# Hybrid block: gated recurrence heads, windowed and dilated attention, gated output projection

A Trainium2 kernel in Tile, and a series of changes to it. Each change is traced through the code, then its result is given.

The input projection multiplies normalised activations, split into an F32R high part and a BF16 low part, by weight pieces that `piece` returns as two F32R tiles, `wh` and `wl`, and a BF16 tile, `wb`; each group of `group_parts` accumulates in `gb` PSUM tiles and a `sink` evacuates it. Eight `hgrn` heads run first, then eight attention pairs, each with a local window of 256 keys and 256 dilated keys per 128-query block, merged into one softmax through `own` and `oth`. `group_parts` is a generator, so projection matmuls of the gate and of the next pair are issued between attention steps. Head outputs go to the DRAM tiles `yD` and are read back for the output projection, which the gated embedding stage follows. No semaphore is written by hand: order comes from accesses to tiles and a few explicit order edges such as `tc.issue_after`, and tags with a fixed number of slots bound how many tiles are live.

## The inputs

The reference program's inputs, by name, type and shape:

~~~text
x: float32 [1, 1024, 2048]
p: float32 [1, 1, 1024, 256]
positions: int32 [1, 1024]
w_in: float32 [1, 2048, 9216]
w_out: float32 [1, 2048, 2048]
g_pre: float32 [1, 2048]
g_post: float32 [1, 2048]
g_hg: float32 [1, 128]
lb_fwd: float32 [2, 1024]
lb_bwd: float32 [2, 1024]
w_pg: float32 [1, 2048, 2048]
w_pp: float32 [1, 256, 2048]
g_ple: float32 [1, 2048]
~~~

## The kernel

This version passes the check below. Parts that the changes do not touch are left out, as marked.

~~~python
import math
from contextlib import ExitStack, nullcontext
from itertools import islice
import numpy as np
import concourse.bass as bass
import concourse.tile as tile
from concourse import mybir
from concourse.masks import make_identity
from concourse._compat import with_exitstack
F32 = mybir.dt.float32
F32R = mybir.dt.float32r
BF16 = mybir.dt.bfloat16
I32 = mybir.dt.int32
AF = mybir.ActivationFunctionType
ALU = mybir.AluOpType
AX = mybir.AxisListType
PSUM = bass.MemoryType.PSUM
DRAM = bass.MemoryType.DRAM
S = 1024
D = 2048
INW = 9216
KT = 16
NEG = -1e30
EPS = 1e-6
PLE = 256
NGB = 4
PRIO = 3000
def sap(t, off, dims):
    return bass.AP(tensor=t.tensor, offset=t.offset + off, ap=[t.ap[0]] + [list(d) for d in dims])
def f32(t):
    return t.bitcast(F32)
def inv_freq():
    return np.array([500000.0 ** (-i / 16) for i in range(0, 16, 2)], np.float32)
class Kern:
    def __init__(self, tc, ctx):
        self.tc = tc
        self.nc = tc.nc
        self.ctx = ctx
        nc = self.nc
        self.cp = ctx.enter_context(tc.tile_pool(name="cp", bufs=1))
        self.wp = ctx.enter_context(tc.tile_pool(name="wp", bufs=3))
        self.ps = ctx.enter_context(tc.tile_pool(name="ps", bufs=1, space=PSUM))
        self.dr = ctx.enter_context(tc.tile_pool(name="dr", bufs=1, space=DRAM))
        self.ident = self.cp.tile([128, 128], F32, name="ident")
        make_identity(nc, self.ident)
        self.rest = None
    def flush(self):
        if self.rest:
            self.rest()
            self.rest = None
    def gb(self):
        return self.ps.tile([128, 512], F32, name="gb", tag="gb", bufs=NGB)
    def wk(self, name, shape=(128, 512)):
        return self.ps.tile(list(shape), F32, name=name, tag="wk", bufs=8 - NGB)
    def piece(self, src, shape, dst=None, prio=True, sub=None):
        nc = self.nc
        with self.tc.high_priority(offset=PRIO) if prio else nullcontext():
            raw = self.wp.tile([128] + shape, F32, name="raw", tag="raw", bufs=3)
            nc.sync.dma_start(raw, src)
            if dst is None:
                wh = self.wp.tile([128] + shape, F32R, name="wh", tag="wh", bufs=3)
                wl = self.wp.tile([128] + shape, F32R, name="wl", tag="wl", bufs=3)
                wb = self.wp.tile([128] + shape, BF16, name="wb", tag="wb", bufs=3)
# ... lines 64 to 68 left out
        return wh, wl, wb
    def group(self, *a):
        for _ in self.group_parts(*a):
            pass
    def group_parts(self, w_in, c0, sink, halves=(0, 1)):
        nc = self.nc
        pb = {hf: self.gb() for hf in halves}
        for p in range(4):
            src = w_in[512 * p:512 * p + 512, c0:c0 + 128].rearrange("(k p) c -> p k c", p=128)
            wh, wl, wb = self.piece(src, [4, 128])
            for hf in halves:
                for k in range(4):
                    kt = 4 * p + k
                    nc.tensor.matmul(pb[hf], wh[:, k], self.uh[hf][:, kt], start=(kt == 0), stop=False)
                    nc.tensor.matmul(pb[hf], wl[:, k], self.uh[hf][:, kt], start=False, stop=False)
            for hf in halves:
                for k in range(4):
                    kt = 4 * p + k
                    mm = nc.tensor.matmul(pb[hf], wb[:, k], self.ul[hf][:, kt], start=False, stop=(kt == KT - 1))
                yield mm
        for hf in halves:
            sink(hf, pb[hf])
    def rstd(self, ss, inv_n, tag):
        nc = self.nc
        n = ss.shape[1]
        m = self.sp.tile([128, n], F32, name=tag + "m")
        r = self.sp.tile([128, n], F32, name=tag + "r")
        t = self.sp.tile([128, n], F32, name=tag + "t")
# ... lines 97 to 104 left out
    def rstd2(self, ss, inv_n, tag):
        nc = self.nc
        V = nc.vector
        n = ss.shape[1]
        m = self.sp.tile([128, n], F32, name=tag + "m")
        r = self.sp.tile([128, n], F32, name=tag + "r")
        t = self.sp.tile([128, n], F32, name=tag + "t")
# ... lines 112 to 124 left out
    def split_evac(self, hi, lo, p):
        nc = self.nc
        a = nc.scalar.copy(hi, p)
        b = nc.vector.tensor_tensor(lo, p, f32(hi), op=ALU.subtract)
        return a, b
    def prenorm(self, x, g_pre, pool, tiles):
        nc = self.nc
        for t in tiles:
            xt = pool.tile([128, D], F32, name="xt", tag="xt", bufs=5)
            nc.sync.dma_start(xt, x[128 * t:128 * t + 128, :])
            if t == 0:
                self.gpre = pool.tile([128, D], F32, name="gpre", tag="gpre", bufs=1)
                nc.sync.dma_start(self.gpre, g_pre[0:1, :].to_broadcast([128, D]))
            jk = pool.tile([128, D], BF16, name="xj", tag="xj", bufs=1)
            ss = self.sp.tile([128, 1], F32, name="xss")
# ... lines 140 to 149 left out
    def hg_consts(self, lbs, g_hg):
        nc = self.nc
        V = nc.vector
# ... lines 153 to 161 left out
        for B in (1, 2, 4, 8):
            a = cp.tile([128, 32], I32, name=f"hgm{B}")
# ... lines 164 to 168 left out
        self.hlo = cp.tile([128, 32], I32, name="hglo")
        V.tensor_scalar(self.hlo, x, 16, None, op0=ALU.is_lt)
        self.lb = cp.tile([128, 2, 8], F32, name="lb")
        self.omlb = cp.tile([128, 2, 8], F32, name="omlb")
        for d, src in enumerate(lbs):
            t = self.sp.tile([128, 2, 8], F32, name="lbt")
            nc.scalar.dma_start(t, src.rearrange("r (h p) -> p r h", p=128))
            m = self.sp.tile([128, 8], F32, name="lbm")
# ... lines 177 to 179 left out
            e = self.sp.tile([128, 2, 8], F32, name="lbe")
# ... lines 181 to 185 left out
        self.ghg = cp.tile([128, 1], F32, name="ghg")
        nc.scalar.dma_start(self.ghg, g_hg.rearrange("o p -> p o"))
    def h2i(self, name):
        return self.sp.tile([128, 32], I32, name=name, bufs=1)
    def h2(self, name):
        return self.big.tile([128, 512], F32, name=name, tag="h2", bufs=5)
    def gate_evac(self, dst, src):
        nc = self.nc
        sg = self.h2("sg")
        nc.scalar.activation(sg, src, AF.Sigmoid)
        nc.vector.tensor_tensor(dst, src, sg, op=ALU.mult)
    def hgrn(self, w_in, h, vsrc, yout):
        nc = self.nc
        V = nc.vector
        big = self.big
        ident = self.ident
        F2 = big.tile([128, 2, S], F32, name="F2", tag="F2", bufs=1)
        vt = big.tile([128, 8, 128], F32, name="hvt", tag="hvt", bufs=1)
        nc.sync.dma_start(vt, vsrc.rearrange("(c p) e -> p c e", p=128))
        def sink_f(d):
            def f(hf, p):
                dst = F2[:, d, 512 * hf:512 * hf + 512]
                nc.scalar.activation(dst, p, AF.Sigmoid)
                V.tensor_scalar(dst, dst, self.omlb[:, d, h:h + 1], self.lb[:, d, h:h + 1], op0=ALU.mult, op1=ALU.add)
            return f
# ... lines 211 to 214 left out
        q = big.tile([128, S], F32, name="hq", tag="hq", bufs=1)
        self.group(w_in, base, lambda hf, p: self.gate_evac(q[:, 512 * hf:512 * hf + 512], p))
        X = big.tile([128, S], F32, name="X", tag="X", bufs=2)
        O = big.tile([128, S], F32, name="O", tag="O", bufs=1)
        Q2 = big.tile([128, 2, S], F32, name="Q2", tag="Q2", bufs=1)
        KD = big.tile([128, S], F32, name="KD", tag="KD", bufs=1)
        TB = big.tile([128, 2032], F32, name="TB", tag="ht", bufs=1)
# ... lines 222 to 229 left out
        T = f2
        n = S
        toff = 0
        acc = big.tile([128, 8, 32], F32, name="hacc", tag="hacc", bufs=1)
        pa = [self.wk("pa", (128, 4, 128)) for _ in range(2)]
        def low(dst, lf, rf):
            for c in range(8):
                for r in range(4):
                    o = 128 * c + 32 * r
                    nc.tensor.matmul(dst(c, r), lf(o), rf(o), start=True, stop=True)
        pt = self.wk("pl", (128, 2, 8, 32))
        low(lambda c, r: pt[32 * r:32 * r + 32, 0, c, :], lambda o: KD[:, o:o + 32], lambda o: q[:, o:o + 32])
        B = 1
        slot = 1
        TT = lambda o, i, t: V.tensor_tensor(o, i, t, op=ALU.mult)
        while B < 128:
# ... lines 246 to 273 left out
            Xn = big.tile([128, S], F32, name="X", tag="X", bufs=2)
# ... lines 275 to 290 left out
            X = Xn
# ... lines 292 to 297 left out
            T = tn
            n = nb
            B *= 2
        ATT = big.tile([128, 8, 128], F32, name="ATT", tag="KD", bufs=1)
# ... lines 302 to 306 left out
        def tr(src, name, tag, eng):
            dst = big.tile([128, 8, 128], F32, name=name, tag=tag, bufs=1)
            for hf in range(2):
                p = self.wk("ptr", (128, 4, 128))
                for c in range(4):
                    o = (4 * hf + c) * 128
                    nc.tensor.transpose(p[:, c], src[:, o:o + 128], ident)
                eng(dst[:, 4 * hf:4 * hf + 4], p)
            return dst
        kt = [tr(X, "hk0", "hq", nc.scalar.copy), None]
        kt[1] = tr(O, "hk1", "hv", V.tensor_copy)
        ST = []
        for d in range(2):
            st = big.tile([128, 8, 128], F32, name="hst", tag="X", bufs=2)
# ... lines 321 to 334 left out
        gt = big.tile([128, S], F32, name="hgt", tag="gt", bufs=1)
        self.group(w_in, base + 4096, lambda hf, p: self.gate_evac(gt[:, 512 * hf:512 * hf + 512], p))
        ss = self.sp.tile([128, 8], F32, name="hss")
# ... lines 338 to 354 left out
        for hf in range(2):
            on = self.h2("hon")
            ons.append(on)
            V.tensor_tensor(on.rearrange("p (a b) -> p a b", a=4), po[hf],
                                   rs[:, 4 * hf:4 * hf + 4, None].to_broadcast([128, 4, 128]), op=ALU.mult)
        def finish():
            for hf in range(2):
                p2 = self.wk("po2")
                for i in range(4):
                    nc.tensor.transpose(p2[:, 128 * i:128 * i + 128], ons[hf][:, 128 * i:128 * i + 128], ident)
                yt = self.h2("hyt")
                V.scalar_tensor_tensor(yt, p2, self.ghg, gt[:, 512 * hf:512 * hf + 512], op0=ALU.mult, op1=ALU.mult)
                nc.sync.dma_start(yout[:, 512 * hf:512 * hf + 512], yt)
        self.rest = finish
    def att_consts(self, positions):
        nc = self.nc
        V = nc.vector
# ... lines 372 to 374 left out
        def ts(name, src, s1, op0, s2=None, op1=None, dt=I32):
            t = sp.tile([128, 1], dt, name=name, bufs=1)
            V.tensor_scalar(t, src, s1, s2, op0=op0, **({} if op1 is None else {"op1": op1}))
            return t
        p_i = sp.tile([128, 1], I32, name="api", bufs=1)
        nc.gpsimd.iota(p_i, pattern=[[0, 1]], base=0, channel_multiplier=1)
        b = ts("ab", p_i, 31, ALU.bitwise_and)
        rho = ts("arho", p_i, 5, ALU.arith_shift_right)
        tl = ts("atl", b, 4, ALU.mult)
        V.tensor_tensor(tl, tl, rho, op=ALU.add)
        pf = sp.tile([128, 1], F32, name="apf", bufs=1)
        V.tensor_copy(pf, p_i)
        tf = sp.tile([128, 1], F32, name="atf", bufs=1)
        V.tensor_copy(tf, tl)
        MK = big.tile([128, 768], F32, name="amask")
        e = self.h2("ae").bitcast(I32)[:, :384]
        nc.gpsimd.iota(e, pattern=[[1, 384]], base=-128, channel_multiplier=0)
        d = self.h2("ad")[:, :384]
        V.tensor_scalar(d, e, pf, None, op0=ALU.subtract)
        V.tensor_copy(e, d)
        V.tensor_scalar(e, e, 3, None, op0=ALU.bitwise_and)
        c2 = self.h2("ac2")[:, :384]
        V.tensor_scalar(c2, e, 0, None, op0=ALU.is_equal)
        V.tensor_tensor(d, d, d, op=ALU.mult)
        V.tensor_scalar(d, d, 64.0 * 64.0, None, op0=ALU.is_le)
        m = MK[:, :384]
        V.tensor_tensor(m, d, c2, op=ALU.mult)
        V.tensor_tensor(d, d, c2, op=ALU.max)
        V.tensor_scalar(d, d, NEG, -NEG, op0=ALU.mult, op1=ALU.add)
        V.scalar_tensor_tensor(m, m, -math.log(2.0), d, op0=ALU.mult, op1=ALU.add)
        e2 = self.h2("ae2").bitcast(I32)[:, :384]
        nc.gpsimd.iota(e2.rearrange("p (r c) -> p r c", r=4), pattern=[[1, 4], [4, 96]], base=-128, channel_multiplier=0)
        m = MK[:, 384:]
        V.tensor_scalar(m, e2, tf, None, op0=ALU.subtract)
        V.tensor_tensor(m, m, m, op=ALU.mult)
        V.tensor_scalar(m, m, 64.0 * 64.0, None, op0=ALU.is_le)
        V.tensor_scalar(m, m, NEG, -NEG, op0=ALU.mult, op1=ALU.add)
        self.MK = MK
        r64 = ts("ar64", p_i, 63, ALU.bitwise_and)
        j8 = ts("aj8", p_i, 7, ALU.bitwise_and)
        inv = sp.tile([128, 1], F32, name="ainv", bufs=1)
        V.memset(inv, 0.0)
        for j, f in enumerate(inv_freq()):
            mm = ts("am", j8, j, ALU.is_equal, dt=F32)
            V.scalar_tensor_tensor(inv, mm, float(f), inv, op0=ALU.mult, op1=ALU.add)
        rot = ts("arot", r64, 16, ALU.is_lt, dt=F32)
        nrot = ts("anrot", rot, -1.0, ALU.mult, 1.0, ALU.add, dt=F32)
        sg = ts("asg", r64, 8, ALU.is_lt, -4.0, ALU.mult, dt=F32)
        V.tensor_scalar(sg, sg, 2.0, None, op0=ALU.add)
        V.tensor_tensor(sg, sg, rot, op=ALU.mult)
        self.RC = big.tile([128, S], F32, name="acos")
        self.RS = big.tile([128, S], F32, name="asin")
        MAG = 12582912.0
        for hf in range(2):
            sl = slice(512 * hf, 512 * hf + 512)
            a = self.h2("aang")
            n = self.h2("an")
            nh = self.h2("anh")
            pi = nh.bitcast(I32)
            nc.scalar.dma_start(pi, positions[0:1, sl].to_broadcast([128, 512]))
            V.tensor_copy(a, pi)
            V.tensor_scalar(a, a, inv, None, op0=ALU.mult)
            V.tensor_scalar(n, a, 1.0 / (2 * math.pi), MAG, op0=ALU.mult, op1=ALU.add)
            V.tensor_scalar(n, n, MAG, None, op0=ALU.subtract)
            V.tensor_scalar(nh, n, 1.0 / 2048, MAG, op0=ALU.mult, op1=ALU.add)
            V.tensor_scalar(nh, nh, MAG, 2048.0, op0=ALU.subtract, op1=ALU.mult)
            V.tensor_tensor(n, n, nh, op=ALU.subtract)
            rem = 2 * math.pi
            for i in range(4):
# ... lines 444 to 452 left out
            RC = self.RC[:, sl]
            RS = self.RS[:, sl]
            nc.scalar.activation(RC, a, AF.Sin, scale=0.5)
            V.scalar_tensor_tensor(n, a, -1.0, a, op0=ALU.mult, op1=ALU.max)
            V.tensor_scalar(n, n, -0.5, math.pi / 2, op0=ALU.mult, op1=ALU.add)
            nc.scalar.activation(RS, n, AF.Sin)
            V.tensor_tensor(RS, RS, RC, op=ALU.mult)
            V.tensor_scalar(RS, RS, sg, None, op0=ALU.mult)
            V.tensor_tensor(RC, RC, RC, op=ALU.mult)
            V.tensor_scalar(RC, RC, -2.0, 1.0, op0=ALU.mult, op1=ALU.add)
            V.tensor_scalar(RC, RC, rot, nrot, op0=ALU.mult, op1=ALU.add)
        self.part = [big.tile([128, 512], F32, name=f"apart{i}") for i in range(2)]
        for t in self.part:
            nc.gpsimd.memset(t, 0.0)
        self.npart = 0
    def rope_evac(self, is_q, hf, src, fin):
        nc = self.nc
        sl = slice(512 * hf, 512 * hf + 512)
        raw = self.h2("araw")
        sc = -0.125 if is_q else 1.0
        nc.scalar.activation(raw, src, AF.Copy, scale=sc)
        pt = self.part[self.npart % 2]
        self.npart += 1
        for o in (0, 64):
            nc.sync.dma_start(pt[o:o + 8, :], raw[o + 8:o + 16, :])
            nc.sync.dma_start(pt[o + 8:o + 16, :], raw[o:o + 8, :])
        pr = self.h2("apr")
        nc.gpsimd.tensor_tensor(pr, pt, self.RS[:, sl], op=ALU.mult)
        nc.vector.tensor_tensor(raw, raw, self.RC[:, sl], op=ALU.mult)
        fin(raw, pr)
    def after(self, inst, mark):
        self.tc.add_manual_dep(inst.ins, mark.ins.name, mybir.DependencyInfo(mybir.DependencyClass.NoSync, mybir.DependencyReason.DATA),
                               reason="issue order")
    @staticmethod
    def wstart(i):
        return 0 if i == 0 else (768 if i == 7 else 128 * i - 64)
    class Pair:
        def __init__(self, K, w_in, hp, vsrc, yout):
            self.K, self.w_in, self.hp, self.vsrc, self.yout = K, w_in, hp, vsrc, yout
            self.nat = (slice(0, 64), slice(64, 128))
            self.qn = {}
            self.sm = {}
            self.fac = {}
        def keys(self):
            K, nat = self.K, self.nat
            nc = K.nc
            V = nc.vector
            self.KS = [K.big.tile([128, 2, S], BF16, name=f"ak{i}", tag=t, bufs=n)
                       for i, (t, n) in enumerate((("X", 2), ("X", 2), ("O", 1)))]
            def sink(hf, p):
                def fin(a, b):
                    kn = K.h2("akn")
                    V.tensor_tensor(kn.rearrange("p (r c) -> p c r", r=4), a.rearrange("p (c r) -> p c r", r=4),
                                    b.rearrange("p (c r) -> p c r", r=4), op=ALU.add)
                    a = kn
                    for s in range(3):
                        for h in range(2):
                            n, m = nat[h], nat[1 - h]
                            ks = self.KS[s][:, h].rearrange("p (r c) -> p r c", r=4)[:, :, 128 * hf:128 * hf + 128]
                            kd = ks[n]
                            an = a[n].rearrange("p (r c) -> p r c", r=4)
                            if s < 2:
                                nc.scalar.copy(kd, an)
                                V.tensor_tensor(an, an, kd, op=ALU.subtract)
                                nc.sync.dma_start(ks[m], kd)
                                if s == 0:
                                    nc.sync.dma_start(self.KS[2][m, h].rearrange("p (r c) -> p r c", r=4)[:, :, 128 * hf:128 * hf + 128], kd)
                            else:
                                V.tensor_copy(kd, an)
                K.rope_evac(False, hf, p, fin)
            return K.group_parts(self.w_in, 1024 + 128 * self.hp, sink)
        def queries(self):
            K = self.K
            def sink(hf, p):
                def fin(a, b):
                    self.qn[hf] = K.h2("aq")
                    K.nc.vector.tensor_tensor(self.qn[hf].rearrange("p (r i b) -> p i b r", i=4, r=4),
                                              a.rearrange("p (i b r) -> p i b r", i=4, r=4),
                                              b.rearrange("p (i b r) -> p i b r", i=4, r=4), op=ALU.add)
                K.rope_evac(True, hf, p, fin)
            return K.group_parts(self.w_in, 128 * self.hp, sink)
        def q_half(self, hf):
            K, nat = self.K, self.nat
            nc = K.nc
            V = nc.vector
            q = self.qn[hf]
            QT = K.big.tile([128, 2, 2, 512], BF16, name="aqt", tag="hv", bufs=1)
            self.QT = QT
            for c in range(2):
                cs = slice(256 * c, 256 * c + 256)
                for h in range(2):
                    n = nat[h]
                    qd = QT[n, h, :, cs]
                    nc.scalar.copy(qd, q[n, None, cs].to_broadcast([64, 2, 256]))
                    V.tensor_tensor(q[n, cs], q[n, cs], QT[n, h, 0, cs], op=ALU.subtract)
                t = K.big.tile([128, 2, 256], BF16, name="aq23", tag="hacc", bufs=1)
                nc.scalar.copy(t[:, 0], q[:, cs])
                V.tensor_tensor(t[:, 1], q[:, cs], t[:, 0], op=ALU.subtract)
                for h in range(2):
                    nc.sync.dma_start(QT[nat[1 - h], h, :, cs], t[nat[h]])
        def loads(self):
            K, vsrc = self.K, self.vsrc
            nc = K.nc
            self.vn = K.big.tile([128, 8, 2, 128], F32, name="avn", tag="ht", bufs=1)
            self.vc = K.big.tile([128, 4, 2, 128], F32, name="avc", tag="hvt", bufs=1)
            for k in range(2):
                nc.sync.dma_start(self.vc[:, :, k], vsrc[512 * k:512 * k + 512, :].rearrange("(p r) e -> p r e", r=4))
            row = vsrc.ap[0][0]
            for i0, st, n in ((0, 7, 2), (1, 1, 6)):
                t0 = K.wstart(i0)
                step = (K.wstart(i0 + st) - t0) * row
                for r in range(4):
                    src = bass.AP(tensor=vsrc.tensor, offset=vsrc.offset + (t0 + r) * row, ap=[[4 * row, 64], [step, n], [1, 128]])
                    nc.sync.dma_start(self.vn[64 * (r % 2):64 * (r % 2) + 64, i0:i0 + st * (n - 1) + 1:st, r // 2], src)
            self.yt = K.big.tile([128, S], F32, name="ayt", tag="gt", bufs=1)
        def scores(self, hf, fill):
            K, KS, QT = self.K, self.KS, self.QT
            nc = K.nc
            V = nc.vector
            sm = [K.big.tile([128, 2, 4, 256], F32, name=f"asm{h}", tag=("F2", "Q2")[h], bufs=1) for h in range(2)]
            own = K.sp.tile([128, 2, 2, 2, 4], F32, name="aown", bufs=1)
            oth = K.sp.tile([128, 2, 2, 2, 4], F32, name="aoth", bufs=1)
            for u, (loc, i) in enumerate(((0, 0), (0, 1), (1, 0), (0, 2), (1, 1), (0, 3), (1, 2), (1, 3))):
                w0 = K.wstart(4 * hf + i)
                sc = K.wk("asc")
                if loc:
                    ql = K.big.tile([128, 4, 4, 32], BF16, name="aql", tag="aql", bufs=3)
                    src = QT.rearrange("p h s (r i b) -> p (h s) r i b", i=4, r=4)[:, :, :, i]
                    (nc.gpsimd.tensor_copy if i % 2 else nc.scalar.copy)(ql, src)
                for h in range(2):
                    for s, sq in ((0, 0), (1, 0), (2, 1)):
                        if loc:
                            st = ql[:, 2 * h + sq].rearrange("p r b -> p (r b)")
                            mv = KS[s][:, h].rearrange("p (r c) -> p r c", r=4)[:, :, w0 // 4:w0 // 4 + 64]
                        else:
                            st = QT[:, h, sq, 128 * i:128 * i + 128]
                            mv = KS[s][:, h, 256 * i:256 * i + 256]
                        nc.tensor.matmul(sc[:, 256 * h:256 * h + 256], st, mv, start=(h == 0 and s == 0),
                                         stop=(s == 2), skip_group_check=True)
                if loc:
                    ms = (w0 - 128 * (4 * hf + i)) // 4 + 32
                    mk = K.MK[:, 384:].rearrange("p (r c) -> p r c", r=4)[:, :, ms:ms + 64]
                else:
                    mk = K.MK[:, 128 - 128 * hf:384 - 128 * hf].rearrange("p (r c) -> p r c", r=4)
                for h in range(2):
                    d = sm[h][:, loc, i]
                    V.tensor_tensor_reduce(out=d.rearrange("p (r c) -> p r c", r=4),
                                           in0=sc[:, 256 * h:256 * h + 256].rearrange("p (r c) -> p r c", r=4), in1=mk, scale=1.0,
                                           scalar=3.0e38, op0=ALU.add, op1=ALU.min, accum_out=own[:, 0, loc, h, i:i + 1])
                    nc.scalar.activation(d, d, AF.Exp, scale=-1.0, bias=own[:, 0, loc, h, i:i + 1],
                                         accum_out=own[:, 1, loc, h, i:i + 1])
                if u % 2:
                    next(fill, None)
            for x in range(4):
                for y in range(4):
                    o = oth[32 * x:32 * x + 32].rearrange("p s l h i -> p (s l h) i")[:, :, y]
                    w = own[32 * y:32 * y + 32].rearrange("p s l h i -> p (s l h) i")[:, :, x]
                    V.tensor_copy(o, w)
            m = K.sp.tile([128, 2, 2, 4], F32, name="afm", bufs=1)
            e = K.sp.tile([128, 2, 2, 2, 4], F32, name="afe", bufs=1)
            for l in range(2):
                V.tensor_tensor(m[:, l], own[:, 0, l], oth[:, 0, 1 - l], op=ALU.min)
                V.tensor_tensor(e[:, 1, l], m[:, l], oth[:, 0, 1 - l], op=ALU.subtract)
            V.tensor_tensor(e[:, 0], m, own[:, 0], op=ALU.subtract)
            nc.scalar.activation(e, e, AF.Exp)
            V.tensor_tensor(own[:, 1], own[:, 1], e[:, 0], op=ALU.mult)
            for l in range(2):
                V.tensor_tensor(e[:, 1, l], e[:, 1, l], oth[:, 1, 1 - l], op=ALU.mult)
            V.tensor_tensor(m, own[:, 1], e[:, 1], op=ALU.add)
            V.reciprocal(m, m)
            V.tensor_tensor(m, m, e[:, 0], op=ALU.mult)
            self.sm[hf] = sm
            self.fac[hf] = m
        def values(self, hf):
            K, vn, vc, yt = self.K, self.vn, self.vc, self.yt
            nc = K.nc
            V = nc.vector
            sm, f = self.sm.pop(hf), self.fac.pop(hf)
            o = K.wk("ao")
            ov = o.rearrange("p (i r b) -> p i r b", i=4, r=4)
            steps = [(l, i) for i in range(4) for l in range(2)]
            pt = {}
            def turn(n):
                l, i = steps[n]
                p = K.wk("apt", (128, 2, 2, 128))
                for h in range(2):
                    d = sm[h][:, l, i]
                    if h:
                        nc.scalar.activation(d, d, AF.Copy, scale=f[:, l, h, i:i + 1])
                    else:
                        V.tensor_scalar(d, d, f[:, l, h, i:i + 1], None, op0=ALU.mult)
                    for c in range(2):
                        nc.tensor.transpose(p[:, h, c], d[:, 128 * c:128 * c + 128], K.ident)
                if n % 2 == 0:
                    pt[n // 2] = K.big.tile([128, 2, 2, 2, 128], F32, name="aPT", tag=("KD", "hq")[n // 2 % 2], bufs=1)
                (nc.scalar.copy if n % 2 else V.tensor_copy)(pt[n // 2][:, n % 2], p)
            def use(n):
                l, i = steps[n]
                P = pt[n // 2][:, n % 2]
                for c in range(2):
                    for h in range(2):
                        hs = slice(64 * h, 64 * h + 64)
                        if l:
                            nc.tensor.matmul(o[hs, 128 * i:128 * i + 128], vn[:, 4 * hf + i, c, hs], P[:, h, c],
                                             start=False, stop=(n == 7 and c == 1), skip_group_check=True)
                        else:
                            nc.tensor.matmul(ov[hs, :, i, :], vc[:, i, c, hs], P[:, h, c].rearrange("p (i b) -> p i b", i=4),
                                             start=(n == 0 and c == 0), stop=False, skip_group_check=True)
            for n in range(10):
                if n < 8:
                    turn(n)
                if n >= 2:
                    use(n - 2)
            nc.scalar.copy(yt[:, 512 * hf:512 * hf + 512].rearrange("p (i b r) -> p i r b", i=4, r=4), ov)
        def gate(self):
            K = self.K
            nc = K.nc
            def sink(hf, p):
                sl = slice(512 * hf, 512 * hf + 512)
                sg = K.h2("sg")
                nc.scalar.activation(sg, p, AF.Sigmoid)
                nc.vector.tensor_tensor(sg, p, sg, op=ALU.mult)
                nc.gpsimd.tensor_tensor(sg, sg, self.yt[:, sl], op=ALU.mult)
                nc.sync.dma_start(self.yout[:, sl], sg)
            return K.group_parts(self.w_in, 3072 + 128 * self.hp, sink)
@with_exitstack
def tile_hybrid(ctx, tc, x, p, positions, w_in, w_out, g_pre, g_post, g_hg, lb_fwd, lb_bwd, w_pg, w_pp, g_ple, out):
    nc = tc.nc
    K = Kern(tc, ctx)
    x2 = x[0]
    out2 = out[0]
    w_in = w_in[0]
    w_out = w_out[0]
    w_pg = w_pg[0]
    w_pp = w_pp[0]
    pin = p[0, 0]
    yD = [K.dr.tile([128, S], F32, name=f"yD{i}") for i in range(16)]
    hD = K.dr.tile([4, 128, D], F32, name="hD")
    up = ctx.enter_context(tc.tile_pool(name="up", bufs=1))
    K.sp = ctx.enter_context(tc.tile_pool(name="sp", bufs=4))
    def halves(name):
        return ([up.tile([128, KT, 512], F32R, name=f"{name}h{i}", tag=f"h{i}") for i in range(2)],
                [up.tile([128, KT, 512], BF16, name=f"{name}l{i}", tag=f"l{i}") for i in range(2)])
    K.uh, K.ul = halves("u")
    V = nc.vector
    vD = [K.dr.tile([S, 512], F32, name=f"vD{i}") for i in range(4)]
    def v_group(cg, toks, pool):
        c0 = (2048, 2560, 7168, 7680)[cg]
        pb = {t: (K.gb() if t < NGB else K.wk("vb")) for t in toks}
        for k in range(KT):
            wh, wl, wb = K.piece(w_in[128 * k:128 * k + 128, c0:c0 + 512], [512], prio=False,
                                 sub=V if len(toks) == 2 and k % 2 else None)
            for t in toks:
                hi = K.uh[t // 4][:, k, 128 * (t % 4):128 * (t % 4) + 128]
                nc.tensor.matmul(pb[t], hi, wh, start=(k == 0), stop=False)
                nc.tensor.matmul(pb[t], hi, wl, start=False, stop=False)
            for t in toks:
                lo = K.ul[t // 4][:, k, 128 * (t % 4):128 * (t % 4) + 128]
                nc.tensor.matmul(pb[t], lo, wb, start=False, stop=(k == KT - 1))
        for t in toks:
            vo = pool.tile([128, 512], F32, name="vo", tag="vo", bufs=3)
            (nc.scalar.copy if t % 2 else V.tensor_copy)(vo, pb[t])
            nc.sync.dma_start(vD[cg][128 * t:128 * t + 128, :], vo)
    with tc.tile_pool(name="p0", bufs=1) as p0:
        warm = K.sp.tile([128, 1], F32, name="warm", bufs=1)
# ... lines 718 to 729 left out
    with tc.tile_pool(name="big", bufs=1) as big:
        K.big = big
        for h in range(8):
            K.hgrn(w_in, h, vD[2 + h // 4][:, 128 * (h % 4):128 * (h % 4) + 128], yD[8 + h])
            if h == 0:
                with tc.issue_after(late[0].ins), tc.issue_after(late[1].ins):
                    K.att_consts(positions)
        heads = [K.Pair(K, w_in, hp, vD[hp // 4][:, 128 * (hp % 4):128 * (hp % 4) + 128], yD[hp]) for hp in range(8)]
        def run(parts, n=8):
            for _ in range(n):
                next(parts, None)
        run(heads[0].queries(), 9)
        K.flush()
        run(heads[0].keys(), 9)
        heads[0].q_half(0)
        for n, a in enumerate(heads):
            b = heads[n + 1] if n < 7 else None
            a.loads()
            g = a.gate()
            if n == 0:
                run(g, 4)
            a.scores(0, g)
            bq = b.queries() if b else iter(())
            run(bq, 4)
            if n == 7:
                run(g, 2)
            a.q_half(1)
            a.values(0)
            a.scores(1, bq if b else islice(g, 2))
            run(bq)
            if b:
                run(b.keys(), 9)
                b.q_half(0)
            a.values(1)
            run(g)
    fin = ctx.enter_context(tc.tile_pool(name="fin", bufs=1))
    Y = [fin.tile([128, 4, D], F32, name=f"Y{i}", tag=f"Y{i}") for i in range(2)]
    yss = [fin.tile([128, 4, 4], F32, name=f"yss{i}") for i in range(2)]
    gss = [fin.tile([128, 4, 4], F32, name=f"gss{i}") for i in range(2)]
    korder = list(range(8, 16)) + list(range(8))
    def s2(name):
        return fin.tile([128, 512], F32, name=name, tag="s2", bufs=3)
    def g2(src, cs):
        t = fin.tile([128, 512], F32, name="g2", tag="g2", bufs=2)
        nc.sync.dma_start(t, src[0:1, cs].to_broadcast([128, 512]))
        return t
    def chunk(q):
        return slice(512 * q, 512 * q + 512)
    def half_tiles(name, hf):
        return (up.tile([128, KT, 512], F32R, name=f"{name}h{hf}", tag=f"h{hf}"),
                up.tile([128, KT, 512], BF16, name=f"{name}l{hf}", tag=f"l{hf}"))
    yT = [half_tiles("y", hf) for hf in range(2)]
    def y_load(hf, k):
        hi, lo = yT[hf]
        with tc.high_priority(offset=PRIO):
            raw = K.wp.tile([128, 512], F32, name="raw", tag="raw", bufs=3)
            nc.sync.dma_start(raw, yD[k][:, chunk(hf)])
            nc.scalar.copy(hi[:, k], raw)
            V.tensor_tensor(lo[:, k], raw, f32(hi[:, k]), op=ALU.subtract)
    def gemm(w, act, order, c0, sink, tail, bank, pre=None, get=None):
        toks = range(4)
        hi, lo = act
# ... lines 792 to 794 left out
        def high(t, k, pc, first):
            a = hi[:, k, 128 * t:128 * t + 128]
            nc.tensor.matmul(pb[t], a, pc[0], start=first, stop=False)
            nc.tensor.matmul(pb[t], a, pc[1], start=False, stop=False)
        def low(t, k, pc, last):
            nc.tensor.matmul(pb[t], lo[:, k, 128 * t:128 * t + 128], pc[2], start=False, stop=last)
        for j, k in enumerate(order):
            if pre:
                pre(j, k)
# ... lines 804 to 811 left out
        for t in toks:
            for i, (k, pc) in enumerate(pcs):
                high(t, k, pc, n == tail and i == 0)
            for i, (k, pc) in enumerate(pcs):
                low(t, k, pc, i == len(pcs) - 1)
            sink(t, pb[t])
    def junk_square(src, acc):
        jk = fin.tile([128, 512], BF16, name="jk", tag="jk", bufs=1)
        nc.scalar.activation(jk, src, AF.Square, accum_out=acc)
    def y_phase(hf, hook):
        for cg in range(4):
            def sink(t, p):
                dst = Y[hf][:, t, chunk(cg)]
                V.tensor_copy(dst, p)
                junk_square(dst, yss[hf][:, t, cg:cg + 1])
            gemm(w_out, yT[hf], korder, 512 * cg, sink, 1, K.gb, lambda j, k: hook(cg, j, k))
    def h_rstd(hf):
        ss = K.sp.tile([128, 4], F32, name="yst")
        V.tensor_reduce(ss, yss[hf], axis=AX.X, op=ALU.add)
        return K.rstd2(ss, 1.0 / D, "y")
# ... lines 832 to 863 left out
    def e_load(hf, dst):
        tc.keep_in_program_order(nc.sync.dma_start(dst, pin[512 * hf:512 * hf + 512, :].rearrange("(t p) c -> p t c", p=128)))
        eT[hf] = (dst, fin.tile([128, 2, 512], F32R, name="eh", tag="eh"), fin.tile([128, 2, 512], BF16, name="el", tag="el"))
    def e_unit(hf, t):
        src, eh, el = eT[hf]
        pp = K.wk("pp", (128, 2, 128))
        for k in range(2):
            nc.tensor.transpose(pp[:, k], src[:, t, 128 * k:128 * k + 128], K.ident)
        K.split_evac(eh[:, :, 128 * t:128 * t + 128], el[:, :, 128 * t:128 * t + 128], pp)
    def e_phase(hf, G, cg):
        def sink(t, p):
            (V.tensor_copy if t % 2 else nc.scalar.copy)(G[:, t, chunk(cg)], p)
        gemm(w_pp, eT[hf][1:], [0, 1], 512 * cg, sink, 1, lambda: K.wk("pe"))
    def g_phase(hf, G, hook, fin_t=None, get=None, tail=1):
        for cg in range(4):
# ... lines 879 to 882 left out
            gq = g2(g_ple, cs)
            def sink(t, p):
                gt = G[:, t, cs]
                sg = s2("sg")
                a = nc.scalar.activation(sg, p, AF.Sigmoid)
                b = V.tensor_tensor(gt, sg, gt, op=ALU.mult)
                junk_square(gt, gss[hf][:, t, cg:cg + 1])
                nc.gpsimd.tensor_tensor(gt, gt, gq, op=ALU.mult)
                if cg == 3 and fin_t:
                    if t:
                        fin_t(t - 1, a, b)
                    if t == 3:
                        fin_t(t)
            gemm(w_pg, hT[hf], list(range(16)), 512 * cg, sink, tail if cg == 3 else 1, K.gb,
                 lambda j, k: hook(cg, j), get if cg == 3 else None)
    YL = [*range(6, 47, 3), 46, 47]
    def yhook0(cg, j, k):
        if cg == 0:
            y_load(0, k)
        else:
            n = 16 * (cg - 1) + j
            if n in YL:
                y_load(1, korder[YL.index(n)])
# ... lines 906 to 908 left out
    def every3(f, ext={}, off=0):
        def hook(cg, j, k=None):
            n = 16 * cg + j
            if n % 3 == off and n // 3 < 17:
                f(n // 3)
            if n in ext:
                ext[n]()
        return hook
    def e_hooks(hf, dst, n0, n1):
        ext = {n1 + t: (lambda t=t: e_unit(hf, t)) for t in range(4)}
        ext[n0] = lambda: e_load(hf, dst)
        return ext
# ... lines 921 to 926 left out
    gs = K.sp.tile([128, 4], F32, name="gst4")
    V.tensor_reduce(gs, gss[0], axis=AX.X, op=ALU.add)
    rg = K.rstd2(gs, 1.0 / D, "y")
    G1 = up.tile([128, 4, D], F32, name="G1", tag="h0")
    def final0(u):
        if u > 15:
            return
        t, q = divmod(u, 4)
        qs = chunk(q)
        ht = s2("hr")
        tc.keep_in_program_order(nc.sync.dma_start(ht, hD[t, :, qs]))
        V.scalar_tensor_tensor(G0[:, t, qs], G0[:, t, qs], rg[:, t:t + 1], ht, op0=ALU.mult, op1=ALU.add)
        nc.scalar.dma_start(out2[128 * t:128 * t + 128, qs], G0[:, t, qs])
    wx = fin.tile([128, 2, 8, 512], F32R, name="wx", tag="Y0")
    wxb = up.tile([128, 8, 512], BF16, name="wxb", tag="l0")
    def getx(j):
        return (wx[:, 0, j - 8], wx[:, 1, j - 8], wxb[:, j - 8]) if j >= 8 else None
    def fin1(t, a=None, b=None):
        ss = K.sp.tile([128, 1], F32, name="gst")
# ... lines 946 to 962 left out
_INS = ['x', 'p', 'positions', 'w_in', 'w_out', 'g_pre', 'g_post', 'g_hg', 'lb_fwd', 'lb_bwd', 'w_pg', 'w_pp', 'g_ple']
_OUTS = [((1, 1024, 2048), 'float32')]
def kernel(**inputs):
# ... lines 966 to 972 left out
    for name in _INS:
        a = _np.ascontiguousarray(inputs[name])
        arrays[f"in_{name}_dram"] = a
        args.append(nc.dram_tensor(f"in_{name}_dram", a.shape, _mybir.dt.from_np(a.dtype), kind="ExternalInput").ap())
    for i, (shape, dtype) in enumerate(_OUTS):
        dt = _mybir.dt.from_np(_np.dtype(dtype))
        args.append(nc.dram_tensor(f"out_{i}_dram", shape, dt, kind="ExternalOutput").ap())
# ... lines 980 to 985 left out
~~~

## The check

Each version is built for the chip and then run in the instruction-level simulator with its race detector on. The run must end, and the outputs must be finite and agree with the reference within bounds. A version can fail by a data race (a PSUM bank conflict among them), a semaphore race, a deadlock, NaN or inf, wrong values, a read of memory that it has not written, or a refusal by the build. The simulator fills memory that was never written with NaN and refuses most reads of bytes that still belong to an earlier tile. Tile gives a tile its slot at its first write; tiles of one tag take their slots in the order in which the code first writes them, while other ready work may be reordered; a deadlock over slots is found when the kernel is built.

## Change 1, to the kernel above

This one passes the check and is taken as given; some later changes start from it.

~~~diff
--- before.py
+++ after.py
@@ -403,7 +403,7 @@
         V.tensor_scalar(d, d, NEG, -NEG, op0=ALU.mult, op1=ALU.add)
         V.scalar_tensor_tensor(m, m, -math.log(2.0), d, op0=ALU.mult, op1=ALU.add)
         e2 = self.h2("ae2").bitcast(I32)[:, :384]
-        nc.gpsimd.iota(e2.rearrange("p (r c) -> p r c", r=4), pattern=[[1, 4], [4, 96]], base=-128, channel_multiplier=0)
+        nc.gpsimd.iota(e2, pattern=[[1, 384]], base=-128, channel_multiplier=0)
         m = MK[:, 384:]
         V.tensor_scalar(m, e2, tf, None, op0=ALU.subtract)
         V.tensor_tensor(m, m, m, op=ALU.mult)
@@ -483,6 +483,7 @@
     def after(self, inst, mark):
         self.tc.add_manual_dep(inst.ins, mark.ins.name, mybir.DependencyInfo(mybir.DependencyClass.NoSync, mybir.DependencyReason.DATA),
                                reason="issue order")
+    starts = [0, 128] + [128 * j - 64 for j in range(1, 8)] + [768, 896]
     @staticmethod
     def wstart(i):
         return 0 if i == 0 else (768 if i == 7 else 128 * i - 64)
@@ -501,24 +502,20 @@
                        for i, (t, n) in enumerate((("X", 2), ("X", 2), ("O", 1)))]
             def sink(hf, p):
                 def fin(a, b):
-                    kn = K.h2("akn")
-                    V.tensor_tensor(kn.rearrange("p (r c) -> p c r", r=4), a.rearrange("p (c r) -> p c r", r=4),
-                                    b.rearrange("p (c r) -> p c r", r=4), op=ALU.add)
-                    a = kn
+                    sl = slice(512 * hf, 512 * hf + 512)
+                    V.tensor_tensor(a, a, b, op=ALU.add)
                     for s in range(3):
                         for h in range(2):
                             n, m = nat[h], nat[1 - h]
-                            ks = self.KS[s][:, h].rearrange("p (r c) -> p r c", r=4)[:, :, 128 * hf:128 * hf + 128]
-                            kd = ks[n]
-                            an = a[n].rearrange("p (r c) -> p r c", r=4)
+                            kd = self.KS[s][n, h, sl]
                             if s < 2:
-                                nc.scalar.copy(kd, an)
-                                V.tensor_tensor(an, an, kd, op=ALU.subtract)
-                                nc.sync.dma_start(ks[m], kd)
+                                nc.scalar.copy(kd, a[n])
+                                V.tensor_tensor(a[n], a[n], kd, op=ALU.subtract)
+                                nc.sync.dma_start(self.KS[s][m, h, sl], kd)
                                 if s == 0:
-                                    nc.sync.dma_start(self.KS[2][m, h].rearrange("p (r c) -> p r c", r=4)[:, :, 128 * hf:128 * hf + 128], kd)
+                                    nc.sync.dma_start(self.KS[2][m, h, sl], kd)
                             else:
-                                V.tensor_copy(kd, an)
+                                V.tensor_copy(kd, a[n])
                 K.rope_evac(False, hf, p, fin)
             return K.group_parts(self.w_in, 1024 + 128 * self.hp, sink)
         def queries(self):
@@ -553,17 +550,13 @@
         def loads(self):
             K, vsrc = self.K, self.vsrc
             nc = K.nc
-            self.vn = K.big.tile([128, 8, 2, 128], F32, name="avn", tag="ht", bufs=1)
+            self.vn = K.big.tile([128, 11, 128], F32, name="avn", tag="ht", bufs=1)
             self.vc = K.big.tile([128, 4, 2, 128], F32, name="avc", tag="hvt", bufs=1)
             for k in range(2):
                 nc.sync.dma_start(self.vc[:, :, k], vsrc[512 * k:512 * k + 512, :].rearrange("(p r) e -> p r e", r=4))
-            row = vsrc.ap[0][0]
-            for i0, st, n in ((0, 7, 2), (1, 1, 6)):
-                t0 = K.wstart(i0)
-                step = (K.wstart(i0 + st) - t0) * row
-                for r in range(4):
-                    src = bass.AP(tensor=vsrc.tensor, offset=vsrc.offset + (t0 + r) * row, ap=[[4 * row, 64], [step, n], [1, 128]])
-                    nc.sync.dma_start(self.vn[64 * (r % 2):64 * (r % 2) + 64, i0:i0 + st * (n - 1) + 1:st, r // 2], src)
+            for i0, n in ((0, 2), (2, 7), (9, 2)):
+                t0 = K.starts[i0]
+                nc.sync.dma_start(self.vn[:, i0:i0 + n], vsrc[t0:t0 + 128 * n, :].rearrange("(c p) e -> p c e", p=128))
             self.yt = K.big.tile([128, S], F32, name="ayt", tag="gt", bufs=1)
         def scores(self, hf, fill):
             K, KS, QT = self.K, self.KS, self.QT
@@ -583,21 +576,16 @@
                     for s, sq in ((0, 0), (1, 0), (2, 1)):
                         if loc:
                             st = ql[:, 2 * h + sq].rearrange("p r b -> p (r b)")
-                            mv = KS[s][:, h].rearrange("p (r c) -> p r c", r=4)[:, :, w0 // 4:w0 // 4 + 64]
+                            mv = KS[s][:, h, w0:w0 + 256]
                         else:
                             st = QT[:, h, sq, 128 * i:128 * i + 128]
-                            mv = KS[s][:, h, 256 * i:256 * i + 256]
+                            mv = KS[s][:, h, i::4]
                         nc.tensor.matmul(sc[:, 256 * h:256 * h + 256], st, mv, start=(h == 0 and s == 0),
                                          stop=(s == 2), skip_group_check=True)
-                if loc:
-                    ms = (w0 - 128 * (4 * hf + i)) // 4 + 32
-                    mk = K.MK[:, 384:].rearrange("p (r c) -> p r c", r=4)[:, :, ms:ms + 64]
-                else:
-                    mk = K.MK[:, 128 - 128 * hf:384 - 128 * hf].rearrange("p (r c) -> p r c", r=4)
+                ms = 384 + (w0 - 128 * (4 * hf + i) + 128) if loc else 128 - 128 * hf
                 for h in range(2):
                     d = sm[h][:, loc, i]
-                    V.tensor_tensor_reduce(out=d.rearrange("p (r c) -> p r c", r=4),
-                                           in0=sc[:, 256 * h:256 * h + 256].rearrange("p (r c) -> p r c", r=4), in1=mk, scale=1.0,
+                    V.tensor_tensor_reduce(out=d, in0=sc[:, 256 * h:256 * h + 256], in1=K.MK[:, ms:ms + 256], scale=1.0,
                                            scalar=3.0e38, op0=ALU.add, op1=ALU.min, accum_out=own[:, 0, loc, h, i:i + 1])
                     nc.scalar.activation(d, d, AF.Exp, scale=-1.0, bias=own[:, 0, loc, h, i:i + 1],
                                          accum_out=own[:, 1, loc, h, i:i + 1])
@@ -653,7 +641,8 @@
                     for h in range(2):
                         hs = slice(64 * h, 64 * h + 64)
                         if l:
-                            nc.tensor.matmul(o[hs, 128 * i:128 * i + 128], vn[:, 4 * hf + i, c, hs], P[:, h, c],
+                            t = K.starts.index(K.wstart(4 * hf + i) + 128 * c)
+                            nc.tensor.matmul(o[hs, 128 * i:128 * i + 128], vn[:, t, hs], P[:, h, c],
                                              start=False, stop=(n == 7 and c == 1), skip_group_check=True)
                         else:
                             nc.tensor.matmul(ov[hs, :, i, :], vc[:, i, c, hs], P[:, h, c].rearrange("p (i b) -> p i b", i=4),
~~~

## Change 2, on top of change 1

~~~diff
--- before.py
+++ after.py
@@ -1,6 +1,5 @@
 import math
 from contextlib import ExitStack, nullcontext
-from itertools import islice
 import numpy as np
 import concourse.bass as bass
 import concourse.tile as tile
@@ -493,6 +492,7 @@
             self.nat = (slice(0, 64), slice(64, 128))
             self.qn = {}
             self.sm = {}
+            self.sg = {}
             self.fac = {}
         def keys(self):
             K, nat = self.K, self.nat
@@ -517,7 +517,7 @@
                             else:
                                 V.tensor_copy(kd, a[n])
                 K.rope_evac(False, hf, p, fin)
-            return K.group_parts(self.w_in, 1024 + 128 * self.hp, sink)
+            K.group(self.w_in, 1024 + 128 * self.hp, sink)
         def queries(self):
             K = self.K
             def sink(hf, p):
@@ -527,7 +527,7 @@
                                               a.rearrange("p (i b r) -> p i b r", i=4, r=4),
                                               b.rearrange("p (i b r) -> p i b r", i=4, r=4), op=ALU.add)
                 K.rope_evac(True, hf, p, fin)
-            return K.group_parts(self.w_in, 128 * self.hp, sink)
+            K.group(self.w_in, 128 * self.hp, sink)
         def q_half(self, hf):
             K, nat = self.K, self.nat
             nc = K.nc
@@ -558,14 +558,14 @@
                 t0 = K.starts[i0]
                 nc.sync.dma_start(self.vn[:, i0:i0 + n], vsrc[t0:t0 + 128 * n, :].rearrange("(c p) e -> p c e", p=128))
             self.yt = K.big.tile([128, S], F32, name="ayt", tag="gt", bufs=1)
-        def scores(self, hf, fill):
+        def scores(self, hf):
             K, KS, QT = self.K, self.KS, self.QT
             nc = K.nc
             V = nc.vector
             sm = [K.big.tile([128, 2, 4, 256], F32, name=f"asm{h}", tag=("F2", "Q2")[h], bufs=1) for h in range(2)]
             own = K.sp.tile([128, 2, 2, 2, 4], F32, name="aown", bufs=1)
             oth = K.sp.tile([128, 2, 2, 2, 4], F32, name="aoth", bufs=1)
-            for u, (loc, i) in enumerate(((0, 0), (0, 1), (1, 0), (0, 2), (1, 1), (0, 3), (1, 2), (1, 3))):
+            for loc, i in ((0, 0), (0, 1), (1, 0), (0, 2), (1, 1), (0, 3), (1, 2), (1, 3)):
                 w0 = K.wstart(4 * hf + i)
                 sc = K.wk("asc")
                 if loc:
@@ -589,8 +589,6 @@
                                            scalar=3.0e38, op0=ALU.add, op1=ALU.min, accum_out=own[:, 0, loc, h, i:i + 1])
                     nc.scalar.activation(d, d, AF.Exp, scale=-1.0, bias=own[:, 0, loc, h, i:i + 1],
                                          accum_out=own[:, 1, loc, h, i:i + 1])
-                if u % 2:
-                    next(fill, None)
             for x in range(4):
                 for y in range(4):
                     o = oth[32 * x:32 * x + 32].rearrange("p s l h i -> p (s l h) i")[:, :, y]
@@ -625,10 +623,7 @@
                 p = K.wk("apt", (128, 2, 2, 128))
                 for h in range(2):
                     d = sm[h][:, l, i]
-                    if h:
-                        nc.scalar.activation(d, d, AF.Copy, scale=f[:, l, h, i:i + 1])
-                    else:
-                        V.tensor_scalar(d, d, f[:, l, h, i:i + 1], None, op0=ALU.mult)
+                    V.tensor_scalar(d, d, f[:, l, h, i:i + 1], None, op0=ALU.mult)
                     for c in range(2):
                         nc.tensor.transpose(p[:, h, c], d[:, 128 * c:128 * c + 128], K.ident)
                 if n % 2 == 0:
@@ -653,17 +648,18 @@
                 if n >= 2:
                     use(n - 2)
             nc.scalar.copy(yt[:, 512 * hf:512 * hf + 512].rearrange("p (i b r) -> p i r b", i=4, r=4), ov)
-        def gate(self):
+            sl = slice(512 * hf, 512 * hf + 512)
+            sg = self.sg.pop(hf)
+            nc.gpsimd.tensor_tensor(sg, sg, yt[:, sl], op=ALU.mult)
+            nc.sync.dma_start(self.yout[:, sl], sg)
+        def gate(self, half):
             K = self.K
-            nc = K.nc
             def sink(hf, p):
-                sl = slice(512 * hf, 512 * hf + 512)
                 sg = K.h2("sg")
-                nc.scalar.activation(sg, p, AF.Sigmoid)
-                nc.vector.tensor_tensor(sg, p, sg, op=ALU.mult)
-                nc.gpsimd.tensor_tensor(sg, sg, self.yt[:, sl], op=ALU.mult)
-                nc.sync.dma_start(self.yout[:, sl], sg)
-            return K.group_parts(self.w_in, 3072 + 128 * self.hp, sink)
+                self.sg[hf] = sg
+                K.nc.scalar.activation(sg, p, AF.Sigmoid)
+                K.nc.vector.tensor_tensor(sg, p, sg, op=ALU.mult)
+            K.group(self.w_in, 3072 + 128 * self.hp, sink, (half,))
 @with_exitstack
 def tile_hybrid(ctx, tc, x, p, positions, w_in, w_out, g_pre, g_post, g_hg, lb_fwd, lb_bwd, w_pg, w_pp, g_ple, out):
     nc = tc.nc
@@ -724,33 +720,22 @@
                 with tc.issue_after(late[0].ins), tc.issue_after(late[1].ins):
                     K.att_consts(positions)
         heads = [K.Pair(K, w_in, hp, vD[hp // 4][:, 128 * (hp % 4):128 * (hp % 4) + 128], yD[hp]) for hp in range(8)]
-        def run(parts, n=8):
-            for _ in range(n):
-                next(parts, None)
-        run(heads[0].queries(), 9)
+        heads[0].keys()
         K.flush()
-        run(heads[0].keys(), 9)
-        heads[0].q_half(0)
+        heads[0].queries()
         for n, a in enumerate(heads):
-            b = heads[n + 1] if n < 7 else None
             a.loads()
-            g = a.gate()
-            if n == 0:
-                run(g, 4)
-            a.scores(0, g)
-            bq = b.queries() if b else iter(())
-            run(bq, 4)
-            if n == 7:
-                run(g, 2)
+            a.q_half(0)
+            a.scores(0)
+            a.gate(0)
+            a.values(0)
             a.q_half(1)
-            a.values(0)
-            a.scores(1, bq if b else islice(g, 2))
-            run(bq)
-            if b:
-                run(b.keys(), 9)
-                b.q_half(0)
+            a.scores(1)
+            if n < 7:
+                heads[n + 1].keys()
+                heads[n + 1].queries()
+            a.gate(1)
             a.values(1)
-            run(g)
     fin = ctx.enter_context(tc.tile_pool(name="fin", bufs=1))
     Y = [fin.tile([128, 4, D], F32, name=f"Y{i}", tag=f"Y{i}") for i in range(2)]
     yss = [fin.tile([128, 4, 4], F32, name=f"yss{i}") for i in range(2)]
~~~

This change replaces the interleaved part generators with whole `group` calls, computes the gate per half into `self.sg`, and moves the multiplication by `yt` into `values`. Two things are to be checked: whether the five `h2` slots serve the held `qn`, `sg` and `ons` tiles and the rope temporaries without a circular wait, and whether each `self.sg[hf]` is written before `values(hf)` pops it.

Tag `h2` has five slots, and a tile waits only on tiles whose readers come earlier in the code if fewer than five are held for later. In `heads[0].keys()` two `ons` tiles are held for `K.flush()`; `araw` and `apr` make four, the second `araw` takes the fifth slot, and the second `apr` needs a tile of the first sink, whose readers all precede it. In `queries()` the peak is the first `aq` with `araw`, `apr` and the second `aq`: four. At `a.gate(1)` the next pair's two `qn` tiles and `sg` make three; at `a.gate(0)`, `qn[1]` and `sg` make two. No circle forms.

`K.group` exhausts `group_parts`, so `gate(half)` runs its sink before returning, with `halves` equal to `(half,)`, and sets `self.sg[half]`. `a.gate(0)` stands before `a.values(0)` and `a.gate(1)` before `a.values(1)`, so each `self.sg.pop(hf)` finds its tile. In `values` the multiplication follows the `nc.scalar.copy` that writes the same half of `yt`, a dependency drawn from the tile access.

Verdict: it passes the check.

Result: the version passed the check.

## Change 3, on top of change 1

~~~diff
--- before.py
+++ after.py
@@ -1,6 +1,5 @@
 import math
 from contextlib import ExitStack, nullcontext
-from itertools import islice
 import numpy as np
 import concourse.bass as bass
 import concourse.tile as tile
@@ -744,9 +743,11 @@
                 run(g, 2)
             a.q_half(1)
             a.values(0)
-            a.scores(1, bq if b else islice(g, 2))
+            a.scores(1, bq if b else g)
             run(bq)
             if b:
+                if n:
+                    run(g, 2)
                 run(b.keys(), 9)
                 b.q_half(0)
             a.values(1)
~~~

This change removes the `islice` import, passes the last pair's `g` itself to `scores(1, ...)`, and advances `g` by two parts before `b.keys()` for middle pairs. Two things are to be checked: whether no use of `islice` remains, and whether the `next(fill, None)` calls leave the `gate` sinks until `values(1)` has written the second half of `yt`.

The printed code names `islice` in the import and in the second `scores` call of the pair loop. This diff deletes both, so no printed line looks the name up any more.

`group_parts` yields eight times, four pieces by two halves, and its ninth `next` calls `sink(hf, pb[hf])` for both halves. One `scores` call advances `fill` four times, at odd `u`. In pairs 0 to 6 the second call advances `bq`, and `g` has at most eight parts behind it when `a.values(1)` runs. In pair 7 `b` is `None`: `a.scores(0, g)` and `run(g, 2)` use six parts, then `scores(1, g)` takes the seventh at u = 1, the eighth at u = 3 and reaches the sinks at u = 5.

`a.values(1)` comes after that call. The sink for hf = 1 therefore reads `self.yt[:, sl]`, columns 512–1023, when only `a.values(0)` has written, and it wrote columns 0–511. The single `gt` slot still holds pair 6's `yt` in the other half. The read is of bytes this tile never wrote, and on a chip the product would use pair 6's output.

Verdict: it reads memory that it has not written, or goes out of bounds.

Result: the version read memory that it had not written, or went out of bounds.

~~~text
RuntimeError: Attempt to read data for sbuf tensor ayt_18330 (id: 2083) accessed memory that's potentially conflicting with
  - ayt_17343 (line 559, id: 1983)
~~~

## Change 4, on top of change 1

~~~diff
--- before.py
+++ after.py
@@ -747,6 +747,8 @@
             a.scores(1, bq if b else islice(g, 2))
             run(bq)
             if b:
+                if n:
+                    run(g, 2)
                 run(b.keys(), 9)
                 b.q_half(0)
             a.values(1)
~~~

This change advances the gate generator `g` by two parts between `run(bq)` and `b.keys()` for every pair except the first and the last. Two things are to be checked: whether the four `gb` slots suffice for the open gate group beside the query and key groups, and whether the `gate` sinks still run only after `values(1)` has filled `yt`.

Each two-half group opens two `gb` tiles at its first `next` and frees them through its sinks at the ninth. When the new `run(g, 2)` executes, `bq` has had 4 parts from `run(bq, 4)`, 4 from `a.scores(1, ...)` and its ninth from `run(bq)`, so its two tiles are on their way out and `g` holds two. `b.keys()` opens two more: four of `NGB = 4`. A `gb` tile of 512 F32 values is one 2 KiB bank, and the Trainium skill ("PSUM — Partial Sum Buffer") says a `first_mm` matmul clears written-bits only in its own bank, so the open groups leave each other's sums alone.

The sinks of `g` need nine parts. Middle pairs take four in `a.scores(0, g)` and two here, six in all, so the last `run(g)`, after `a.values(1)`, holds the ninth. Pair 0 skips the new line with eight taken, and pair 7 takes 4 + 2 + 2 = 8. In every pair `a.values(0)` and `a.values(1)` have written both halves of `yt` first.

Verdict: it passes the check.

Result: the version passed the check.

## Change 5, on top of change 4

~~~diff
--- before.py
+++ after.py
@@ -403,7 +403,7 @@
         V.tensor_scalar(d, d, NEG, -NEG, op0=ALU.mult, op1=ALU.add)
         V.scalar_tensor_tensor(m, m, -math.log(2.0), d, op0=ALU.mult, op1=ALU.add)
         e2 = self.h2("ae2").bitcast(I32)[:, :384]
-        nc.gpsimd.iota(e2, pattern=[[1, 384]], base=-128, channel_multiplier=0)
+        nc.gpsimd.iota(e2.rearrange("p (r c) -> p r c", r=4), pattern=[[1, 4], [4, 96]], base=-128, channel_multiplier=0)
         m = MK[:, 384:]
         V.tensor_scalar(m, e2, tf, None, op0=ALU.subtract)
         V.tensor_tensor(m, m, m, op=ALU.mult)
~~~

This change makes the `iota` that fills `e2` produce its 384 offsets grouped by residue modulo 4 instead of in ascending order. Two things are to be checked: whether the pattern writes all 384 columns of `e2`, and whether column by column the slice `K.MK[:, ms:ms + 256]` in `scores` describes the same keys as the local scores it is added to.

The view `e2.rearrange("p (r c) -> p r c", r=4)` has 4 rows of 96, and the pattern `[[1, 4], [4, 96]]` puts -128 + r + 4c into column 96r + c. All 384 columns are written, and every offset from -128 to 255 occurs once, so nothing is read unwritten.

`keys` stores token t in column t of `KS`, and `mv = KS[s][:, h, w0:w0 + 256]` makes local score column c key w0 + c. For block 0, w0 = 0 and `ms` is 512, so column c reads local mask column 128 + c. Key 17 reads column 145, where r = 1 and c = 49: offset 69 in place of 17.

For the query of token 0, `tf` is 0; 69 squared exceeds 64.0 * 64.0, so key 17, well inside the window, has 1e30 added and vanishes in the `AF.Exp` with `scale=-1.0`. Key 80 reads column 208, offset -62, and is admitted although it lies 80 tokens away. The softmax runs over the wrong keys, and the outputs are wrong.

Verdict: it gives wrong values.

Result: the version gave wrong values.

~~~text
output 0 (1, 1024, 2048): relative error 3.929e-02 (under 2e-2 is asked for); farthest at (0, 17, 25): 1.954190731048584 for 1.3299239873886108
~~~

## Change 6, on top of change 4

~~~diff
--- before.py
+++ after.py
@@ -507,15 +507,17 @@
                     for s in range(3):
                         for h in range(2):
                             n, m = nat[h], nat[1 - h]
-                            kd = self.KS[s][n, h, sl]
+                            ks = self.KS[s][:, h].rearrange("p (r c) -> p r c", r=4)[:, :, 128 * hf:128 * hf + 128]
+                            kd = ks[n]
+                            an = a[n].rearrange("p (r c) -> p r c", r=4)
                             if s < 2:
-                                nc.scalar.copy(kd, a[n])
-                                V.tensor_tensor(a[n], a[n], kd, op=ALU.subtract)
-                                nc.sync.dma_start(self.KS[s][m, h, sl], kd)
+                                nc.scalar.copy(kd, an)
+                                V.tensor_tensor(an, an, kd, op=ALU.subtract)
+                                nc.sync.dma_start(ks[m], kd)
                                 if s == 0:
-                                    nc.sync.dma_start(self.KS[2][m, h, sl], kd)
+                                    nc.sync.dma_start(self.KS[2][m, h].rearrange("p (r c) -> p r c", r=4)[:, :, 128 * hf:128 * hf + 128], kd)
                             else:
-                                V.tensor_copy(kd, a[n])
+                                V.tensor_copy(kd, an)
                 K.rope_evac(False, hf, p, fin)
             return K.group_parts(self.w_in, 1024 + 128 * self.hp, sink)
         def queries(self):
~~~

This change makes the `keys` sink write `KS` through a four-row rearranged view, reading `a` through a matching four-way split, instead of through the contiguous slice `sl`. Two things are to be checked: whether the copies to the other partition half in `ks[m]` and `self.KS[2]` use the positions of `kd`, and whether each key lands in the column where `scores` reads it.

`ks` views `KS` as 4 rows of 256 columns and keeps columns 128·hf to 128·hf + 127 of each. `kd` is `ks[n]`; the first copy goes to `ks[m]` and the second to the same view of `self.KS[2]`. Both partition halves thus use equal columns, and the two values of hf together write all 1024.

In the version it starts from, `V.tensor_tensor(a, a, b, op=ALU.add)` leaves `a` in token order, so `an` row r, column c is token 512·hf + 128r + c. It is stored in `KS` column 256r + 128·hf + c. Tokens 128–255 go to columns 256–383, and columns 128–255 receive tokens 512–639.

`scores` still reads `KS[s][:, h, w0:w0 + 256]`. For block 0 that gives keys 0–127 and 512–639, while `K.MK` describes keys 0–255 and `vn` supplies their value rows. The dilated read `i::4` keeps its residue, but six of its eight runs of 32 keys change places against mask and `vc` in the same way. Weights meet the wrong values, and the outputs are wrong.

Verdict: it gives wrong values.

Result: the version gave wrong values.

~~~text
output 0 (1, 1024, 2048): relative error 6.878e-02 (under 2e-2 is asked for); farthest at (0, 316, 827): -3.023707866668701 for -3.9592223167419434
~~~

## Change 7, on top of change 4

~~~diff
--- before.py
+++ after.py
@@ -576,16 +576,21 @@
                     for s, sq in ((0, 0), (1, 0), (2, 1)):
                         if loc:
                             st = ql[:, 2 * h + sq].rearrange("p r b -> p (r b)")
-                            mv = KS[s][:, h, w0:w0 + 256]
+                            mv = KS[s][:, h].rearrange("p (r c) -> p r c", r=4)[:, :, w0 // 4:w0 // 4 + 64]
                         else:
                             st = QT[:, h, sq, 128 * i:128 * i + 128]
-                            mv = KS[s][:, h, i::4]
+                            mv = KS[s][:, h, 256 * i:256 * i + 256]
                         nc.tensor.matmul(sc[:, 256 * h:256 * h + 256], st, mv, start=(h == 0 and s == 0),
                                          stop=(s == 2), skip_group_check=True)
-                ms = 384 + (w0 - 128 * (4 * hf + i) + 128) if loc else 128 - 128 * hf
+                if loc:
+                    ms = (w0 - 128 * (4 * hf + i)) // 4 + 32
+                    mk = K.MK[:, 384:].rearrange("p (r c) -> p r c", r=4)[:, :, ms:ms + 64]
+                else:
+                    mk = K.MK[:, 128 - 128 * hf:384 - 128 * hf].rearrange("p (r c) -> p r c", r=4)
                 for h in range(2):
                     d = sm[h][:, loc, i]
-                    V.tensor_tensor_reduce(out=d, in0=sc[:, 256 * h:256 * h + 256], in1=K.MK[:, ms:ms + 256], scale=1.0,
+                    V.tensor_tensor_reduce(out=d.rearrange("p (r c) -> p r c", r=4),
+                                           in0=sc[:, 256 * h:256 * h + 256].rearrange("p (r c) -> p r c", r=4), in1=mk, scale=1.0,
                                            scalar=3.0e38, op0=ALU.add, op1=ALU.min, accum_out=own[:, 0, loc, h, i:i + 1])
                     nc.scalar.activation(d, d, AF.Exp, scale=-1.0, bias=own[:, 0, loc, h, i:i + 1],
                                          accum_out=own[:, 1, loc, h, i:i + 1])
~~~

This change makes `scores` read `KS` and the local part of `K.MK` through four-row rearranged views, and take dilated keys as contiguous blocks of 256. Two things are to be checked: whether the key columns read from `KS` are those that `keys` stored for that window or residue, and whether the mask view `mk` lists its offsets in the order of those score columns.

In the version it starts from, `kd = self.KS[s][n, h, sl]` stores token t in column t. The new local view takes columns w0 // 4 to w0 // 4 + 63 of each of 4 rows of 256. For block 0 these are tokens 0–63, 256–319, 512–575 and 768–831, where the window is 0–255. The dilated read `KS[s][:, h, 256 * i:256 * i + 256]` takes tokens 256i to 256i + 255 in place of those with residue i.

`e2` still ascends from -128 to 255, so the local mask seen as 4 rows of 96 has row r starting at -128 + 96r. For block 0 `ms` is 32, and the four rows give offsets -96 to -33, 0 to 63, 96 to 159 and 192 to 255. The score of token 0 meets offset -96, which for the query of token 0 is outside 64 and is masked.

All slices stay in bounds, as `ms` + 64 is at most 96. `values` still pairs the columns with `vn` and `vc` in their old order, so keys, mask and values disagree and the outputs are wrong.

Verdict: it gives wrong values.

Result: the version gave wrong values.

~~~text
output 0 (1, 1024, 2048): relative error 8.006e-02 (under 2e-2 is asked for); farthest at (0, 857, 1932): 1.9945182800292969 for 3.0896005630493164
~~~
